# A change to a kernel

A Trainium2 kernel in raw Bass. Each change is traced through the code before it is run; then its result is given, and at the end why.

## The inputs

From the reference program:

~~~python
D_MODEL = 1024
BATCH = 1
SEQ = 512
DEPTH = 2
DEC_BATCH = 8
DEC_SEQ = 1
PAST_LEN = 256
PAGE_SIZE = 128
N_SUB = 3
POOL_WINDOWS = (2, 4, 8, 16)
POOL_GROUPS = 4
POOL_GROUP_DIM = D_MODEL // 16
POOL_WIDTH = POOL_GROUPS * POOL_GROUP_DIM
POOL_STATE = max(POOL_WINDOWS) - 1
HGRN_HEADS = 4
HGRN_K = 128
HGRN_V = D_MODEL // 16
HGRN_F_WIDTH = HGRN_HEADS * HGRN_K
HGRN_I_WIDTH = HGRN_HEADS * HGRN_V
HGRN_CHUNK = 64
F_FLOOR = 1e-30
N_HEADS = 8
N_KV_HEADS = 2
HEAD_DIM = 64
GROUP = N_HEADS // N_KV_HEADS
ATTN_WIDTH = N_HEADS * HEAD_DIM
KV_WIDTH = N_KV_HEADS * HEAD_DIM
IDX_HEADS = 4
IDX_DIM = 64
TOPK_MAX = 256
Q_BLOCK = 128
ROPE_THETA = 10000.0
ATTN_SCALE = HEAD_DIM ** -0.5
IDX_SCALE = (IDX_DIM * IDX_HEADS) ** -0.5
NEG_BIG = -1e30
N_BRANCH = 3
D_FF = 2816
EPS = 1e-6
IN_WIDTH = sum(IN_SPLITS)
kernel_name = 'hybrid_pool_hgrn2_dsa_macaron_step'
~~~

The reference program's inputs, by name, type and shape:

~~~text
x_prompt: float32 [1, 512, 1024]
x_sample: float32 [8, 1, 1024]
c_prompt: float32 [1, 1024]
c_sample: float32 [8, 1024]
cache_k: float32 [2, 20, 128, 2, 64]
cache_v: float32 [2, 20, 128, 2, 64]
cache_ki: float32 [2, 20, 128, 64]
page_table: int32 [8, 2]
state_pool: float32 [2, 8, 15, 256]
state_hgrn: float32 [2, 8, 4, 128, 64]
ada_w: float32 [2, 1024, 9216]
ada_b: float32 [2, 9216]
norm_g: float32 [2, 3, 1024]
ffn_wg: float32 [2, 2, 1024, 2816]
ffn_wu: float32 [2, 2, 1024, 2816]
ffn_wd: float32 [2, 2, 2816, 1024]
w_in: float32 [2, 1024, 5956]
pool_w: float32 [2, 4, 64, 64]
pool_scale: float32 [2, 256]
hgrn_lb: float32 [2, 512]
hgrn_onorm: float32 [2, 64]
q_norm: float32 [2, 64]
k_norm: float32 [2, 64]
w_ba: float32 [2, 256, 1024]
w_bb: float32 [2, 256, 1024]
w_bc: float32 [2, 512, 1024]
w_out: float32 [2, 1024, 1024]
~~~

## The kernel

This version passes the check below. Parts that the changes do not touch are left out, as marked.

~~~python
import numpy as np
import concourse.bass as bass
from concourse import mybir
from contextlib import ExitStack
F32 = mybir.dt.float32
F32R = mybir.dt.float32r
U32 = mybir.dt.uint32
I32 = mybir.dt.int32
ACT = mybir.ActivationFunctionType
ALU = mybir.AluOpType
AX = mybir.AxisListType
P = 128
DEPTH = 2
D_MODEL = 1024
KT = D_MODEL // P
SEQ = 512
NB = 8
COLS = SEQ + NB
HALF = COLS // 2
TT = SEQ // P
D_FF = 2816
UP = (12, 10)
assert sum(UP) * P == D_FF
N_SUB = 3
# ... lines 25 to 29 left out
NH, NKV, HD = 8, 2, 64
IDXH = 4
PAST = 256
PAGES = 2
# ... lines 34 to 43 left out
PRIMED = 1
SLOT = 2048
ROT = 15
CC = 1 + NB
SEGMENTS = []
for _f in (0, 1):
# ... lines 50 to 53 left out
    if _f == 0:
        SEGMENTS += [("token", 8, SLOT), ("hgrn", 4, SLOT), ("merge", 16, SLOT), ("out", 4, SLOT)]
SLOT0, _at = {}, 0
for _name, _n, _ in SEGMENTS:
    SLOT0[_name] = _at
# ... lines 59 to 65 stand in the diff
                  ("up10", 4 * UP[0]), ("down10", 2 * KT), ("up11", 4 * UP[1]), ("down11", 2 * KT)]:
    assert _at % 4 == 0
    MAIN0[_name] = _at
    _at += _n
LAYER_MAIN = _at
def slot_end(stage, s):
    if stage == "merge":
        return 24 * (s // 4) + (4, 8, 12, 24)[s % 4]
    return (s + 1) * {"do": 2, "to": 3}.get(stage[:2], 4)
# ... lines 75 to 77 left out
Y_HEADS = 4 + 3 + TT
STORES = 8
# ... lines 80 to 85 stand in the diff
        keys += [(l, "norm", 0, h) for h in (0, 1)] + [(l, "norm", 1, h) for h in (0, 1)]
        keys += [(l, "pooled", c) for c in (0, 1, 2)]
        keys += [(l, "ya", c, h) for c in (0, 1) for h in (0, 1)]
        keys += [(l, "rotT", t, part) for t in range(TT + 1) for part in (0, 1)]
        for hd in range(HH):
# ... lines 91 to 117 left out
def constants():
# ... lines 119 to 148 left out
    c["rope"] = rope.reshape(TT + 1, P, 2, HD).transpose(1, 0, 2, 3).astype(np.float32)
    row = np.zeros((NB, NB, P), np.float32)
    row[np.arange(NB), np.arange(NB)] = 1.0
    c["row_select"] = row
# ... lines 153 to 158 stand in the diff
    return {k: np.ascontiguousarray(v, dtype=np.float32) for k, v in c.items()}
def build(nc, d):
    ctx = ExitStack()
    with ctx:
        cursor = [16512]
        def sb(name, shape, dt=F32, at=None):
            size = 4 * int(np.prod(shape[1:]))
            if at is None:
                at = cursor[0]
                cursor[0] += -(-size // 32) * 32
            assert at + size <= 229368, (name, at + size)
            return nc.alloc_sbuf_tensor_at(name, list(shape), dt, offset=at)
        x = sb("x", [P, KT, COLS])
        h_hi = sb("h_hi", [P, KT, SEQ + P], F32R)
        h_lo = sb("h_lo", [P, KT, SEQ + P], F32R)
# ... lines 174 to 181 stand in the diff
        ident = sb("ident", [P, P])
        ones = sb("ones", [P, P])
        lb = sb("lb", [P, DEPTH, HH])
        lb_rest = sb("lb_rest", [P, DEPTH, HH])
# ... lines 186 to 191 left out
        gather_heads = sb("gather_heads", [NB * NH, NB])
        page_ids = sb("page_ids", [1, NB * PAGES], I32)
        x_tmp = sb("x_tmp", [P, NB])
        base = cursor[0]
        def area(name, shape, at, dt=F32):
            return sb(name, shape, dt, base + at)
        mid_hi = area("mid_hi", [P, UP[0], COLS], 0, F32R)
        mid_lo = area("mid_lo", [P, UP[0], COLS], 24960, F32R)
# ... lines 200 to 231 left out
        hf = area("hf", [P, COLS], 18720)
# ... lines 233 to 290 left out
        bank = [ctx.enter_context(nc.psum_tensor(f"bank{b}", [P, 512], F32)) for b in range(8)]
        ada_bank = bank[7]
        def sem(name):
            return ctx.enter_context(nc.semaphore(name))
        const_loaded = sem("const_loaded")
        x_loaded = sem("x_loaded")
        w_loaded = [sem(f"w_loaded{j}") for j in range(2)]
        head_split = [sem(f"head_split{j}") for j in range(2)]
# ... lines 299 to 306 stand in the diff
        side_taken = [sem(f"side_taken{b}") for b in range(3)]
        setup_done = sem("setup_done")
# ... lines 309 to 345 left out
        mrg_ready = sem("mrg_ready")
        mrg_hi_ready = sem("mrg_hi_ready")
        mrg_lo_ready = sem("mrg_lo_ready")
# ... lines 349 to 355 stand in the diff
            n = SIDE[key]
            return n, n % 3, n // 3
        def wait_main(eng, unit):
            eng.wait_ge(main_full, unit + 1)
        def wait_side(eng, *key):
            n, b, _ = side_unit(*key)
            eng.wait_ge(side_full, n + 1)
            return bank[4 + b], side_taken[b]
        def wait_side_taken(eng, *key):
            n, b, use = side_unit(*key)
            eng.wait_ge(side_taken[b], use + 1)
        def main_use(l, stage, r=0):
            return (LAYER_MAIN * l + MAIN0[stage]) // 4 + r
        def slot_use(l, stage, r=0):
            return (LAYER_SLOTS * l + SLOT0[stage]) // 2 + r
# ... lines 371 to 394 left out
        def _(sp):
            sp.dma_start(cond[:], d["cond"]).then_inc(const_loaded, 16)
            for k in range(2):
                sp.dma_start(x[:, 4 * k:4 * k + 4, :], d["x"][:, 4 * k:4 * k + 4, :]).then_inc(x_loaded, 16)
# ... lines 399 to 405 stand in the diff
                sp.dma_start(tile[:], src).then_inc(const_loaded, 16)
            sp.dma_start(onorm[:], d["hgrn_onorm"].partition_broadcast(P)).then_inc(const_loaded, 16)
# ... lines 408 to 414 stand in the diff
                use = slot_use(l, stage, r)
                sp.wait_ge(w_split[j], use + PRIMED)
                n = USED[stage]
                sp.dma_start(raw[j][:, 0:n],
                             d["w"][bass.ds(l * LAYER_SLOTS + SLOT0[stage] + 2 * r + j, 1), :, 0:n]
                             .rearrange("o p n -> p (o n)")).then_inc(w_loaded[j], 16)
            with sp.Fori(0, ADA_SLOTS // 2) as r:
                for j in range(2):
# ... lines 423 to 442 stand in the diff
            sp.wait_ge(stored, 16 * (2 + DEPTH * STORES))
        @block.gpsimd
        def _(pool):
            for semaphore in primed:
                pool.sem_inc(semaphore, PRIMED)
# ... lines 448 to 486 stand in the diff
                            wait_main(act, main_unit(l, stage, 8 * r + 4 * j + 2 * hf))
                            act.wait_ge(main_taken[2 * hf + 1], use + PRIMED)
                            s.activation(silu_g[:, hf, :], bank[2 * hf][:, 0:HALF], ACT.Silu)\
                             .then_inc(main_taken[2 * hf], 1)
# ... lines 491 to 499 stand in the diff
                    act.wait_ge(x_updated, x_updates(sub))
# ... lines 501 to 509 left out
                s.copy(h_hi[:, :, SEQ:COLS], h_s[:]).then_inc(h_hi_ready, 1)
# ... lines 511 to 522 left out
            def token_major(l):
                heads = {3: slice(0, 8, 2), 4: slice(1, 8, 2), 6: slice(10, 14)}
                for slot in range(8):
                    for u in range(3):
# ... lines 527 to 533 left out
                        if slot == 0:
                            s.copy(pool_u[:, tl, :], src).then_inc(done, 1)
                        elif slot == 1:
                            s.copy(h_i[:, tl, :], src).then_inc(done, 1)
                        elif slot == 2:
                            s.activation(h_g[:, tl, :], src, ACT.Silu).then_inc(done, 1)
                        elif slot in heads:
                            s.copy(rot[:, tl, heads[slot], :], src.rearrange("p t (h n) -> p t h n", n=HD)).then_inc(done, 1)
                        elif slot == 5:
                            s.copy(rot[:, tl, 8:10, :].rearrange("p t h n -> p t (h n)"), src[:, :, 0:P])
                            s.copy(vals[:, tl, :], src[:, :, P:2 * P]).then_inc(done, 1)
# ... lines 545 to 550 stand in the diff
            def pool_branch(l):
# ... lines 552 to 557 left out
                for c in range(2):
                    src, done = wait_side(act, l, "pooled", c)
                    s.copy(pooled[:, c, 0:SEQ], src[:, :]).then_inc(done, 1)
                src, done = wait_side(act, l, "pooled", 2)
                s.copy(pooled[:, :, SEQ:COLS], src[:, 0:2 * NB].rearrange("p (c n) -> p c n", c=2)).then_inc(done, 1)
                for c in range(2):
                    for hf in range(2):
                        src, _ = wait_side(act, l, "ya", c, hf)
# ... lines 566 to 582 left out
            def hgrn(l):
                for hd in range(HH):
                    use = main_use(l, "hgrn", hd)
                    if hd > 0:
                        wait_side_taken(act, l, "delta", hd - 1)
                        wait_side_taken(act, l, "level", hd - 1, LEVELS[-1])
                    for hf in range(2):
                        wait_main(act, main_unit(l, "hgrn", 4 * hd + hf))
                        s.copy(hq[:, half(hf)], bank[hf][:, 0:HALF]).then_inc(main_taken[hf], 1)
                    for hf in range(2):
# ... lines 593 to 598 stand in the diff
                    s.copy(h_o[:, 0:TT, hd, :], src[:, 0:TT * HV].rearrange("p (c n) -> p c n", c=TT)).then_inc(done, 1)
# ... lines 600 to 604 left out
                s.copy(h_o[0:NB, TT, :, :].rearrange("p h v -> p (h v)"), src[0:NB, 0:HIW]).then_inc(done, 1)
# ... lines 606 to 609 left out
                for c in range(3):
                    src, _ = wait_side(act, l, "ybT", c)
# ... lines 612 to 624 left out
            def prompt_attention(l, t):
# ... lines 626 to 635 left out
                src, _ = wait_side(act, l, "ycT", t)
                s.copy(yc_hi[:, :, t * P:(t + 1) * P], src[:, :].rearrange("p (c n) -> p c n", c=4)).then_inc(y_hi_ready, 1)
            def sample_attention(l, page_regs):
# ... lines 639 to 658 left out
                s.copy(wi_sel[:], src[0:NB * IDXH, 0:NB]).then_inc(done, 1)
                act.wait_ge(s_neg_ready, l + 1)
# ... lines 661 to 686 stand in the diff
                rotary(l)
                hgrn(l)
# ... lines 689 to 696 left out
                if page_regs is None:
                    page_regs = [act.value_load(page_ids[0:1, n:n + 1], min_val=0, max_val=d["cache_k"].shape[1] - 1)
# ... lines 699 to 707 stand in the diff
            steps = Chain(dve, vector_step)
# ... lines 709 to 715 stand in the diff
            dve.wait_ge(lb_exp, 2)
            link(v.tensor_tensor(lb_tmp[:, 2], lb_tmp[:, 0], lb_tmp[:, 1], ALU.add))
# ... lines 718 to 720 left out
            link(v.tensor_tensor(lb_tmp[:, 1], lb_tmp[:, 0], lb_tmp[:, 1], ALU.add))
# ... lines 722 to 738 stand in the diff
                if j3 != 1:
                    link(v.tensor_scalar(md[:, 16:24, :], md[:, 16:24, :], 0.5, None, ALU.mult))
# ... lines 741 to 748 left out
                v.tensor_tensor(h_s[:], h_s[:], md[:, 0:8, 1:CC], ALU.add).then_inc(scaled_ready, 1)
                for k in range(KT + 1):
# ... lines 751 to 754 left out
                    if k == 0:
                        dve.wait_ge(h_hi_ready, 9 * sub + 1)
                        dve.wait_ge(scaled_ready, 9 * sub + 1)
                        v.tensor_tensor(h_lo[:, :, SEQ:COLS], h_s[:], h_hi[:, :, SEQ:COLS].bitcast(F32),
                                        ALU.subtract).then_inc(h_lo_ready, 1)
                    else:
                        dve.wait_ge(h_hi_ready, 9 * sub + 1 + k)
# ... lines 762 to 768 stand in the diff
                            use = main_use(l, stage, 2 * r + j)
                            n = count0 + 4 * r + 2 * j + hf
                            wait_main(dve, main_unit(l, stage, 8 * r + 4 * j + 2 * hf + 1))
                            dve.wait_ge(main_taken[2 * hf], use + 1 + PRIMED)
                            v.tensor_tensor(prod[:, hf, :], silu_g[:, hf, :], bank[2 * hf + 1][:, 0:HALF],
                                            ALU.mult).then_inc(main_taken[2 * hf + 1], 1)
                            dve.wait_ge(main_taken[2 * hf + 1], use + 1 + PRIMED)
                            dve.wait_ge(mid_hi_ready, n + 1)
                            at = bass.ds(2 * r + j, 1)
# ... lines 778 to 787 stand in the diff
                with dve.Fori(0, slots // 2) as r:
                    steps.loop(r, links, slots // 2)
                    for n in range(tiles):
                        at = r * tiles + n
                        for hf in range(2):
                            b = (2 * n + hf) % 4
                            wait_main(dve, main_unit(l, stage, 2 * tiles * r + 2 * n + hf))
                            if hf == 0:
                                cols = slice(0, HALF)
                            else:
                                cols = slice(HALF, SEQ)
                                link(v.tensor_tensor(x_tmp[:], bank[b][:, SEQ - HALF:HALF],
                                                     md[:, bass.ds(at + 16, 1), 1:CC].rearrange("p o c -> p (o c)"),
                                                     ALU.mult))
                            xs = x[:, bass.ds(at, 1), cols].rearrange("p o n -> p (o n)")
                            v.scalar_tensor_tensor(out=xs, in0=bank[b][:, 0:cols.stop - cols.start],
                                                   scalar=md[:, bass.ds(at + 16, 1), 0:1].rearrange("p o c -> p (o c)"),
                                                   in1=xs, op0=ALU.mult, op1=ALU.add).then_inc(main_taken[b], 1)
                        xs = x[:, bass.ds(at, 1), SEQ:COLS].rearrange("p o n -> p (o n)")
                        v.tensor_tensor(xs, xs, x_tmp[:], ALU.add).then_inc(x_updated, 1)
                        dve.wait_ge(x_updated, x0 + at + 1)
                    steps.end()
# ... lines 810 to 846 left out
            def hgrn(l):
# ... lines 848 to 960 left out
            def prompt_attention(l, t):
# ... lines 962 to 987 left out
                v.tensor_tensor(yc_lo[:, :, t * P:(t + 1) * P], src[:, :].rearrange("p (c n) -> p c n", c=4),
# ... lines 989 to 996 stand in the diff
                v.memset(q_blk[:], 0.0)
# ... lines 998 to 1050 left out
            def merge(l):
                with dve.Fori(0, 4) as r:
                    steps.loop(r, 4, 4)
                    for n in range(2):
                        for hf in range(2):
                            for b in range(3):
                                g = 12 + 6 * n + 3 * hf + b
                                wait_main(dve, main_unit(l, "merge", 24 * r + g))
                                if b == 0:
                                    dve.wait_ge(main_taken[3], main_use(l, "merge", 6 * r + 3) + PRIMED)
                                last = v.tensor_tensor(part[:, b, :], gate_s[:, 3 * n + b, half(hf)],
                                                       bank[g % 4][:, 0:HALF], ALU.mult)
                                last.then_inc(main_taken[g % 4], 1)
                                dve.wait_ge(main_taken[g % 4], main_use(l, "merge", 6 * r + g // 4) + 1 + PRIMED)
                            link(v.tensor_tensor(part[:, 0, :], part[:, 0, :], part[:, 1, :], ALU.add))
                            v.tensor_tensor(part[:, 2, :], part[:, 0, :], part[:, 2, :], ALU.add).then_inc(mrg_ready, 1)
                            dve.wait_ge(mrg_ready, 16 * l + 4 * r + 2 * n + hf + 1 + PRIMED)
                            dve.wait_ge(mrg_hi_ready, 16 * l + 4 * r + 2 * n + hf + 1)
                            at = bass.ds(2 * r + n, 1)
                            v.tensor_tensor(mrg_lo[:, at, half(hf)].rearrange("p o n -> p (o n)"), part[:, 2, :],
# ... lines 1071 to 1092 stand in the diff
                        hgrn(l)
                        dve.wait_ge(causal_loaded, 16 * (l + 1))
# ... lines 1095 to 1104 left out
        def _(pe):
            mm = nc.tensor.matmul
            order = [0]
            def open_side(*key):
                n, b, use = side_unit(*key)
# ... lines 1110 to 1114 left out
            def product(out, blocks, ws, xs):
                (wh, wl), (xh, xl) = ws, xs
                for n, (wb, xb) in enumerate(blocks):
                    mm(out, wh(wb), xh(xb), start=(n == 0), stop=False)
                    mm(out, wl(wb), xh(xb), start=False, stop=False)
                    last = mm(out, wh(wb), xl(xb), start=False, stop=(n == len(blocks) - 1))
                return last
            def weights(j):
                def blk(tile):
                    return lambda n: tile[:, n * P:(n + 1) * P]
                return blk(w_hi[j]), blk(w_lo[j])
            def moving(hi, lo, hf):
                return (lambda k: hi[:, k, half(hf)]), (lambda k: lo[:, k, half(hf)])
            def wait_slot(l, stage, r, j):
# ... lines 1129 to 1143 stand in the diff
                for k in range(KT):
                    pe.wait_ge(squared, KT * sub + k + 1)
                    for hf in range(2):
                        last = mm(outs[hf][:, 0:HALF], ones[:], sq[:, k, half(hf)], start=(k == 0), stop=(k == KT - 1))
# ... lines 1148 to 1154 stand in the diff
                        use = main_use(l, stage, 2 * r + j)
                        for hf in range(2):
                            for which in range(2):
                                take_main(2 * hf + which, use)
# ... lines 1159 to 1176 stand in the diff
                    wait_slot(l, "token", r, j)
                    width = 256 if slot < 7 else HD + IDXH
                    for u in range(3):
                        unit = main_unit(l, "token", 3 * slot + u)
# ... lines 1181 to 1239 left out
            def hgrn(l):
# ... lines 1241 to 1307 left out
            def prompt_index(l, t):
                nk = (t + 1) * P
                for h in range(IDXH):
                    out = open_side(l, "index", t, h)
                    rows = slice((h % 2) * HD, (h % 2 + 1) * HD)
                    mm(out[:, 0:nk], rotT[rows, 5 + h // 2, t * P:(t + 1) * P], rotT[rows, 7, 0:nk],
# ... lines 1314 to 1319 stand in the diff
                        n, g = divmod(h, 4)
                        rows = slice(n * HD, (n + 1) * HD)
                        last = mm(out[:, 0:nk], rotT[rows, g, t * P:(t + 1) * P], rotT[rows, 4, 0:nk], start=True, stop=True)
                    elif kind == "probT":
# ... lines 1324 to 1327 left out
                    else:
                        wait_side_taken(pe, l, "probT", t, 2 * h)
                        wait_side_taken(pe, l, "probT", t, 2 * h + 1)
                        for i in range(2):
                            head = 2 * h + i
                            n = head // 4
                            for kb in range(t + 1):
# ... lines 1335 to 1348 stand in the diff
                    out = open_side(l, "kT_page", j)
# ... lines 1350 to 1399 left out
            def merge(l):
                wait_side_taken(pe, l, "s_oT")
                with pe.Fori(0, 4) as r:
# ... lines 1403 to 1412 left out
                    for n in range(2):
                        for hf in range(2):
                            for br, (first, count) in enumerate(((0, 2), (2, 2), (4, 4))):
# ... lines 1416 to 1418 left out
                                product(bank[g % 4][:, 0:HALF],
                                        [(n * KT + first + k, first + k - off) for k in range(count)],
                                        weights(1), moving(hi, lo, hf)).then_inc(main_full, 1)
                pe.wait_ge(mrg_lo_ready, 16 * (l + 1))
                with pe.Fori(0, 2) as r:
                    for j in range(2):
                        wait_slot(l, "out", r, j)
                        for a in range(2):
                            for hf in range(2):
                                b = 2 * a + hf
# ... lines 1429 to 1451 stand in the diff
                        rotary(l)
                        hgrn(l)
# ... lines 1454 to 1460 left out
def kernel(**inputs):
# ... lines 1462 to 1464 left out
    def blocks(w):
        k, n = w.shape
        return w.reshape(k // P, P, n // P, P).transpose(1, 2, 0, 3)
    def per_slot(w, tiles):
        p, n, k, _ = w.shape
        return w.reshape(p, n // tiles, tiles * k * P).transpose(1, 0, 2)
    w = np.zeros((DEPTH * LAYER_SLOTS, P, SLOT), np.float32)
    for l in range(DEPTH):
        at = LAYER_SLOTS * l
        w_in = a["w_in"][l]
        cuts = np.cumsum((256, 512, 512, 256, 256, 512, 128, 128, 256, 64, 4))
        u, hq, hf, hi, hg, aq, ak, av, iq, ik, iw, gl = np.split(w_in, cuts, axis=1)
        for f in (0, 1):
            g_b, u_b = blocks(a["ffn_wg"][l, f]), blocks(a["ffn_wu"][l, f])
            down = blocks(a["ffn_wd"][l, f])
            first = 0
# ... lines 1481 to 1487 left out
        token = [u, hi, hg, aq[:, 0:256], aq[:, 256:512], np.concatenate([ak, av], 1), iq,
# ... lines 1489 to 1499 left out
        for r in range(4):
            for q in range(3):
                w[s0 + 4 * r + q] = gates[:, 3 * r + q]
# ... lines 1503 to 1509 stand in the diff
        half = slice((g % 2) * POOL_G, (g % 2 + 1) * POOL_G)
        pool_w[:, half, g // 2, half] = a["pool_w"][:, g]
    gamma = np.ones((DEPTH, ROT, HD), np.float32)
# ... lines 1513 to 1571 left out
~~~

## The check

Each version is built for the chip and then run in the instruction-level simulator with its race detector on. The run must end, and the outputs must be finite and agree with the reference within bounds. A version can fail by a data race, a semaphore race, a deadlock, NaN or inf, wrong values, a read of memory that it has not written, or a refusal by the build. The simulator fills memory that was never written with NaN and refuses most reads of bytes that still belong to an earlier tile. The race detector takes semaphore waits and drains, with what follows from them, as order. Queue order serves between TensorE's matmuls and transposes, except in the row-tile case below; on another engine it does not order a compute instruction's write after an earlier compute instruction's read, whatever the distance. It also counts as data races, when nothing orders them, two engines on one PSUM bank and 32-partition quadrant, reads included; two matmuls from different row tiles of one tiling mode into one bank and quadrant; and two Pool instructions in which different Q7 cores both read or both write the same 16 partitions, the cores being counted from each operand's start partition. A wait on an engine's compute instruction covers its earlier compute instructions. Most reads of SBUF or PSUM bytes last written under another tensor's name are refused, padding included.

## Change 1, to the kernel above

~~~diff
--- before.py
+++ after.py
@@ -59,7 +59,11 @@
     _at += _n
 LAYER_SLOTS = _at
 USED = {name: used for name, _, used in SEGMENTS}
-ADA_SLOTS = 12
+SLOTS = {name: n for name, n, _ in SEGMENTS}
+ADA_CHUNKS = 4
+ADA_N = 384
+ADA_SLOTS = 2 * KT
+ADA_Q = ADA_N // P
 MAIN0, _at = {}, 0
 for _name, _n in [("up00", 4 * UP[0]), ("down00", 2 * KT), ("up01", 4 * UP[1]), ("down01", 2 * KT),
                   ("token", 24), ("hgrn", 16), ("merge", 96), ("out", 16),
@@ -80,6 +84,8 @@
 X_TILES = 5 * KT
 def x_updates(sub):
     return X_TILES * (sub // N_SUB) + (0, 2 * KT, 3 * KT)[sub % N_SUB]
+def mixer_adas(l):
+    return [sub for sub in (N_SUB * l + 2, N_SUB * l + 3) if sub < DEPTH * N_SUB]
 def side_order():
     keys = []
     for l in range(DEPTH):
@@ -153,6 +159,10 @@
     col = np.zeros((P, 2 * NB - 1), np.float32)
     col[:, NB - 1] = 1.0
     c["col_select"] = col
+    sel = np.zeros((ADA_CHUNKS, 32, ADA_CHUNKS, CC), np.float32)
+    for j in range(ADA_CHUNKS):
+        sel[j, np.arange(CC), j, np.arange(CC)] = 1.0
+    c["ada_select"] = sel.reshape(P, ADA_CHUNKS, CC)
     c["spread_idx"] = np.repeat(np.eye(NB, dtype=np.float32), IDXH, 1)
     c["spread_heads"] = np.repeat(np.eye(NB, dtype=np.float32), NH, 1)
     c["gather_heads"] = np.ascontiguousarray(c["spread_heads"].T)
@@ -174,8 +184,10 @@
         raw = [sb(f"raw{j}", [P, SLOT]) for j in range(2)]
         w_hi = [sb(f"w_hi{j}", [P, SLOT], F32R) for j in range(2)]
         w_lo = [sb(f"w_lo{j}", [P, SLOT], F32R) for j in range(2)]
-        ada_w = [sb(f"ada_w{j}", [P, 2, KT, P]) for j in range(2)]
-        mod = [sb(f"mod{j}", [P, 24, CC]) for j in range(2)]
+        ada_w = [sb(f"ada_w{j}", [P, ADA_CHUNKS, ADA_N]) for j in range(2)]
+        ada_row = sb("ada_row", [P, ADA_N])
+        mod = [sb(f"mod{j}", [P, 24, CC]) for j in range(N_SUB)]
+        ada_select = sb("ada_select", [P, ADA_CHUNKS, CC])
         ada_b = sb("ada_b", [P, DEPTH * N_SUB, 24])
         norm_g = sb("norm_g", [P, DEPTH * N_SUB, KT])
         cond = sb("cond", [P, KT, CC])
@@ -299,8 +311,10 @@
         w_split = [sem(f"w_split{j}") for j in range(2)]
         ada_loaded = [sem(f"ada_loaded{j}") for j in range(2)]
         ada_used = [sem(f"ada_used{j}") for j in range(2)]
+        ada_taken0 = sem("ada_taken0")
+        ada_row_ready = sem("ada_row_ready")
+        ada_turned = sem("ada_turned")
         ada_taken = sem("ada_taken")
-        slots_seen = sem("slots_seen")
         main_full = sem("main_full")
         main_taken = [sem(f"main_taken{b}") for b in range(4)]
         side_full = sem("side_full")
@@ -349,7 +363,7 @@
         vector_step = sem("vector_step")
         scalar_step = sem("scalar_step")
         table_ids = sem("table_ids")
-        primed = main_taken + w_split + ada_used + [ada_taken, mrg_ready]
+        primed = main_taken + w_split + ada_used + [mrg_ready]
         def main_unit(l, stage, n=0):
             return LAYER_MAIN * l + MAIN0[stage] + n
         def side_unit(*key):
@@ -399,7 +413,8 @@
             for name, tile in (("ada_b", ada_b), ("norm_g", norm_g), ("ident", ident), ("hgrn_lb", lb),
                                ("pool_scale", pool_scale), ("col_select", col_select),
                                ("spread_idx", spread_idx), ("spread_heads", spread_heads),
-                               ("gather_heads", gather_heads), ("page_table", page_ids)):
+                               ("gather_heads", gather_heads), ("page_table", page_ids),
+                               ("ada_select", ada_select)):
                 src = d[name]
                 if name == "spread_idx":
                     src = src.rearrange("b (c h) -> b c h", h=IDXH)
@@ -408,7 +423,7 @@
             def load_ada(sub, r, j):
                 use = sub * (ADA_SLOTS // 2) + r
                 sp.wait_ge(ada_used[j], use + PRIMED)
-                sp.dma_start(ada_w[j][:].rearrange("p a k n -> p (a k n)"),
+                sp.dma_start(ada_w[j][:].rearrange("p a n -> p (a n)"),
                              d["ada"][bass.ds(sub * ADA_SLOTS + 2 * r + j, 1)].rearrange("o p n -> p (o n)"))\
                   .then_inc(ada_loaded[j], 16)
             def load_w(l, stage, r, j):
@@ -423,20 +438,17 @@
                     load_ada(0, r, j)
             for l in range(DEPTH):
                 for stage, slots, _ in SEGMENTS:
-                    ada = None
-                    if stage == "up00":
-                        ada = N_SUB * l + 1
-                    elif stage == "up10" and l + 1 < DEPTH:
-                        ada = N_SUB * (l + 1)
+                    ada = {"down00": 0, "down01": ADA_SLOTS // 4}.get(stage)
                     if stage == "merge":
-                        with sp.Fori(0, ADA_SLOTS // 2) as r:
-                            for j in range(2):
-                                load_ada(N_SUB * l + 2, r, j)
+                        for sub in mixer_adas(l):
+                            with sp.Fori(0, ADA_SLOTS // 2) as r:
+                                for j in range(2):
+                                    load_ada(sub, r, j)
                     with sp.Fori(0, slots // 2) as r:
                         for j in range(2):
                             load_w(l, stage, r, j)
                             if ada is not None:
-                                load_ada(ada, r, j)
+                                load_ada(N_SUB * l + 1, ada + r, j)
             sp.wait_ge(x_updated, x_updates(DEPTH * N_SUB))
             for k in range(2):
                 sp.dma_start(d["y"][:, 4 * k:4 * k + 4, :], x[:, 4 * k:4 * k + 4, :]).then_inc(stored, 16)
@@ -448,39 +460,49 @@
             pool.memset(ones[:], 1.0).then_inc(setup_done, 1)
             pool.memset(h_hi[:, :, COLS:].bitcast(F32), 0.0).then_inc(setup_done, 1)
             pool.memset(h_lo[:, :, COLS:].bitcast(F32), 0.0).then_inc(setup_done, 1)
-            def split(j, use, n, filled):
-                pool.wait_ge(w_loaded[j], 16 * use + 16)
-                if filled is not None:
-                    pool.wait_ge(main_full, filled)
-                pool.sem_inc(slots_seen, 1)
-                pool.tensor_copy(w_hi[j][:, 0:n], raw[j][:, 0:n]).then_inc(head_split[j], 1)
-                pool.wait_ge(head_split[j], use + 1)
-                pool.tensor_tensor(w_lo[j][:, 0:n], raw[j][:, 0:n], w_hi[j][:, 0:n].bitcast(F32),
-                                   ALU.subtract).then_inc(w_split[j], 1)
-            before = [None, None]
             for l in range(DEPTH):
                 for stage, slots, n in SEGMENTS:
-                    first = LAYER_MAIN * l + MAIN0[stage]
-                    body = 4 if stage == "merge" else 2
-                    for s in range(body):
-                        split(s % 2, slot_use(l, stage, s // 2), n, before[s] if s < 2 else first + slot_end(stage, s - 2))
-                    per = slot_end(stage, body - 1)
-                    with pool.Fori(1, slots // body) as r:
-                        for s in range(body):
-                            split(s % 2, slot_use(l, stage, r * (body // 2) + s // 2), n,
-                                  first + per * r + slot_end(stage, s - 2))
-                    before = [first + slot_end(stage, slots - 2), first + slot_end(stage, slots - 1)]
+                    with pool.Fori(0, slots // 2) as r:
+                        for j in range(2):
+                            pool.wait_ge(head_split[j], slot_use(l, stage, r) + 1)
+                            pool.tensor_tensor(w_lo[j][:, 0:n], raw[j][:, 0:n], w_hi[j][:, 0:n].bitcast(F32),
+                                               ALU.subtract).then_inc(w_split[j], 1)
         @block.scalar
         def _(act):
             steps = Chain(act, scalar_step)
             s = nc.scalar
             load_sp = act.dma_start
-            act.wait_ge(const_loaded, 16 * 12)
+            act.wait_ge(const_loaded, 16 * 13)
             s.activation(cond[:], cond[:], ACT.Silu).then_inc(cond_ready, 1)
             act.wait_ge(lb_exp, 1)
             s.activation(lb_tmp[:, 0:2, :], lb_tmp[:, 0:2, :], ACT.Exp).then_inc(lb_exp, 1)
-            def ffn_up(l, stage, count0, tiles):
-                with act.Fori(0, tiles // 2) as r:
+            def head(l, stage, r, j, filled):
+                act.wait_ge(w_loaded[j], 16 * (slot_use(l, stage, r) + 1))
+                if filled is not None:
+                    act.wait_ge(main_full, filled)
+                n = USED[stage]
+                s.copy(w_hi[j][:, 0:n], raw[j][:, 0:n]).then_inc(head_split[j], 1)
+            stages = [(l, name, n) for l in range(DEPTH) for name, n, _ in SEGMENTS]
+            def head_after(l, stage, slot):
+                filled = LAYER_MAIN * l + MAIN0[stage] + slot_end(stage, slot)
+                at = [i for i, (l_, name, _) in enumerate(stages) if (l_, name) == (l, stage)][0]
+                ahead = slot + 2
+                if ahead >= stages[at][2]:
+                    ahead -= stages[at][2]
+                    at += 1
+                if at < len(stages):
+                    head(stages[at][0], stages[at][1], ahead // 2, ahead % 2, filled)
+            def down(l, stage):
+                first = LAYER_MAIN * l + MAIN0[stage]
+                per = slot_end(stage, 0)
+                with act.Fori(0, SLOTS[stage] // 2 - 1) as r:
+                    for j in range(2):
+                        head(l, stage, r + 1, j, first + per * (2 * r + j + 1))
+                for slot in (SLOTS[stage] - 2, SLOTS[stage] - 1):
+                    head_after(l, stage, slot)
+            def ffn_up(l, stage, tiles):
+                first = LAYER_MAIN * l + MAIN0[stage]
+                def turn(r, last):
                     for j in range(2):
                         for hf in range(2):
                             use = main_use(l, stage, 2 * r + j)
@@ -491,9 +513,16 @@
                             act.wait_ge(main_taken[2 * hf + 1], use + 1 + PRIMED)
                             s.copy(mid_hi[:, bass.ds(2 * r + j, 1), half(hf)].rearrange("p o n -> p (o n)"),
                                    prod[:, hf, :]).then_inc(mid_hi_ready, 1)
+                        if last:
+                            head_after(l, stage, 2 * r + j)
+                        else:
+                            head(l, stage, r + 1, j, first + 4 * (2 * r + j + 1))
+                with act.Fori(0, tiles // 2 - 1) as r:
+                    turn(r, False)
+                turn(tiles // 2 - 1, True)
             def norm(sub):
                 l, j3 = divmod(sub, N_SUB)
-                md = mod[sub % 2]
+                md = mod[sub % N_SUB]
                 if sub == 0:
                     act.wait_ge(x_loaded, 32)
                 else:
@@ -545,6 +574,7 @@
                         else:
                             s.copy(rot[:, tl, 14, :], src[:, :, 0:HD])
                             s.copy(wi[:, tl, :], src[:, :, HD:HD + IDXH]).then_inc(done, 1)
+                    head_after(l, "token", slot)
             def last_token_unit(eng, l, n=23):
                 unit = main_unit(l, "token", n)
                 eng.wait_ge(main_taken[unit % 4], unit // 4 + 1 + PRIMED)
@@ -593,6 +623,7 @@
                         wait_main(act, main_unit(l, "hgrn", 4 * hd + 2 + hf))
                         s.activation(hf_t[:, half(hf)], bank[2 + hf][:, 0:HALF], ACT.Sigmoid)\
                          .then_inc(main_taken[2 + hf], 1)
+                    head_after(l, "hgrn", hd)
                     src, done = wait_side(act, l, "kbT", hd)
                     s.copy(kbT[:], src[:, :].rearrange("p (c n) -> p c n", c=TT)).then_inc(done, 1)
                     src, done = wait_side(act, l, "o", hd)
@@ -661,26 +692,41 @@
                 s.activation(prob_s[:], prob_s[:], ACT.Exp, scale=ATTN_SCALE, bias=st_s[:, 1:2],
                              accum_out=st_s[:, 2:3]).then_inc(s_probs_ready, 1)
             def merge(l):
-                with act.Fori(0, 4) as r:
+                first = LAYER_MAIN * l + MAIN0["merge"]
+                def turn(r, last):
+                    def next_head(slot):
+                        if last:
+                            head_after(l, "merge", 4 * r + slot)
+                        else:
+                            ahead = slot + 2
+                            head(l, "merge", 2 * r + ahead // 2, ahead % 2, first + 24 * r + slot_end("merge", slot))
                     for g in range(12):
                         tile, hf = divmod(g, 2)
-                        use = main_use(l, "merge", 6 * r + g // 4)
                         wait_main(act, main_unit(l, "merge", 24 * r + g))
                         if g == 0:
                             act.wait_ge(mrg_ready, 16 * l + 4 * r + PRIMED)
                         s.activation(gate_s[:, tile, half(hf)], bank[g % 4][:, 0:HALF], ACT.Sigmoid)\
                          .then_inc(main_taken[g % 4], 1)
+                        if g % 4 == 3:
+                            next_head(g // 4)
                     for n in range(2):
                         for hf in range(2):
                             act.wait_ge(mrg_ready, 16 * l + 4 * r + 2 * n + hf + 1 + PRIMED)
                             s.copy(mrg_hi[:, bass.ds(2 * r + n, 1), half(hf)].rearrange("p o n -> p (o n)"),
                                    part[:, 2, :]).then_inc(mrg_hi_ready, 1)
+                    next_head(3)
+                with act.Fori(0, 3) as r:
+                    turn(r, False)
+                turn(3, True)
             hf_t = hf
             page_regs = None
+            for j in range(2):
+                head(0, "up00", 0, j, None)
             for l in range(DEPTH):
                 norm(N_SUB * l)
-                ffn_up(l, "up00", 0, UP[0])
-                ffn_up(l, "up01", 0, UP[1])
+                for p_ in range(2):
+                    ffn_up(l, f"up0{p_}", UP[p_])
+                    down(l, f"down0{p_}")
                 norm(N_SUB * l + 1)
                 token_major(l)
                 pool_branch(l)
@@ -699,9 +745,11 @@
                                  for n in range(NB * PAGES)]
                 sample_attention(l, page_regs)
                 merge(l)
+                down(l, "out")
                 norm(N_SUB * l + 2)
-                ffn_up(l, "up10", 0, UP[0])
-                ffn_up(l, "up11", 0, UP[1])
+                for p_ in range(2):
+                    ffn_up(l, f"up1{p_}", UP[p_])
+                    down(l, f"down1{p_}")
         @block.vector
         def _(dve):
             v = nc.vector
@@ -709,7 +757,7 @@
             link = steps.link
             def bc(ap, shape):
                 return ap.to_broadcast(shape)
-            dve.wait_ge(const_loaded, 16 * 12)
+            dve.wait_ge(const_loaded, 16 * 13)
             link(v.tensor_tensor(lb_tmp[:, 2], lb[:, 0], lb[:, 1], ALU.max))
             link(v.tensor_tensor(lb_tmp[:, 0], lb[:, 0], lb_tmp[:, 2], ALU.subtract))
             v.tensor_tensor(lb_tmp[:, 1], lb[:, 1], lb_tmp[:, 2], ALU.subtract).then_inc(lb_exp, 1)
@@ -722,17 +770,21 @@
             link(v.tensor_tensor(lb[:, 0], lb_tmp[:, 0], lb_tmp[:, 0], ALU.subtract))
             link(v.tensor_tensor(lb[:, 1], lb_tmp[:, 1], lb_tmp[:, 0], ALU.subtract))
             link(v.tensor_scalar(lb_rest[:], lb[:], -1.0, 1.0, ALU.mult, ALU.add))
-            def take_ada(sub, r, j):
-                dve.wait_ge(ada_used[j], sub * (ADA_SLOTS // 2) + r + 1 + PRIMED)
-                at = 4 * r + 2 * j
-                v.tensor_tensor(mod[sub % 2][:, bass.ds(at, 2), :],
-                                ada_bank[:, 0:2 * CC].rearrange("p (a c) -> p a c", a=2),
-                                bc(ada_b[:, sub, bass.ds(at, 2)].unsqueeze(2), [P, 2, CC]),
-                                ALU.add).then_inc(ada_taken, 1)
+            def ada_rows(sub, hh):
+                dve.wait_ge(ada_used[1], (ADA_SLOTS * sub + KT * (hh + 1)) // 2 + PRIMED)
+                v.tensor_copy(ada_row[:], ada_bank[:, 0:ADA_N]).then_inc(ada_row_ready, 1)
+            def ada_take(sub, hh):
+                dve.wait_ge(ada_turned, 2 * sub + hh + 1)
+                src = ada_bank[:, ADA_N:ADA_N + ADA_Q * ADA_CHUNKS * CC]
+                tiles = "p (a h q) -> p h q a"
+                v.tensor_tensor(mod[sub % N_SUB][:].rearrange("p (a h q) c -> p h q a c", h=2, q=ADA_Q)[:, hh],
+                                src.rearrange("p (q a c) -> p q a c", q=ADA_Q, a=ADA_CHUNKS),
+                                bc(ada_b[:, sub, :].rearrange(tiles, h=2, q=ADA_Q)[:, hh].unsqueeze(3),
+                                   [P, ADA_Q, ADA_CHUNKS, CC]), ALU.add).then_inc(ada_taken, 1)
             def norm(sub):
                 l, j3 = divmod(sub, N_SUB)
-                md = mod[sub % 2]
-                dve.wait_ge(ada_taken, ADA_SLOTS * (sub + 1) + PRIMED)
+                md = mod[sub % N_SUB]
+                dve.wait_ge(ada_taken, 2 * (sub + 1))
                 link(v.scalar_tensor_tensor(out=md[:, 8:16, :], in0=md[:, 8:16, :], scalar=1.0,
                                             in1=bc(norm_g[:, sub, :].unsqueeze(2), [P, KT, CC]),
                                             op0=ALU.add, op1=ALU.mult))
@@ -762,7 +814,7 @@
                         v.scalar_tensor_tensor(out=h_lo[:, k - 1, 0:SEQ], in0=scaled[:, k - 1, :],
                                                scalar=md[:, k - 1, 0:1], in1=h_hi[:, k - 1, 0:SEQ].bitcast(F32),
                                                op0=ALU.add, op1=ALU.subtract).then_inc(h_lo_ready, 1)
-            def ffn_up(l, stage, ada, tiles, count0):
+            def ffn_up(l, stage, tiles, count0):
                 with dve.Fori(0, tiles // 2) as r:
                     for j in range(2):
                         for hf in range(2):
@@ -778,10 +830,8 @@
                             v.tensor_tensor(mid_lo[:, at, half(hf)].rearrange("p o n -> p (o n)"), prod[:, hf, :],
                                             mid_hi[:, at, half(hf)].rearrange("p o n -> p (o n)").bitcast(F32),
                                             ALU.subtract).then_inc(mid_lo_ready, 1)
-                        if ada is not None:
-                            take_ada(ada, r, j)
             def residual(l, stage, sub, per_slot, slots):
-                md = mod[sub % 2]
+                md = mod[sub % N_SUB]
                 tiles = per_slot * 2
                 x0 = x_updates(sub) + (KT if stage in ("down01", "down11") else 0)
                 links = tiles
@@ -989,8 +1039,10 @@
                                 yc_hi[:, :, t * P:(t + 1) * P].bitcast(F32), ALU.subtract).then_inc(done, 1)
                 if t + 1 < TT:
                     make_mask(t + 1)
-                for n in range(3 * t, 3 * t + 3):
-                    take_ada(N_SUB * l + 2, n // 2, n % 2)
+                sub, hh = N_SUB * l + 2 + t // 2, t % 2
+                if sub in mixer_adas(l):
+                    ada_rows(sub, hh)
+                    ada_take(sub, hh)
             def sample_attention(l):
                 v.tensor_copy(rotT_s[:], rotT[:, :, SEQ:COLS]).then_inc(rotT_copied, 1)
                 dve.wait_ge(rotT_copied, l + 1)
@@ -1071,22 +1123,25 @@
                                             mrg_hi[:, at, half(hf)].rearrange("p o n -> p (o n)").bitcast(F32),
                                             ALU.subtract).then_inc(mrg_lo_ready, 1)
                     steps.end()
-            with dve.Fori(0, ADA_SLOTS // 2) as r:
-                for j in range(2):
-                    take_ada(0, r, j)
+            v.memset(ada_bank[:], 0.0).then_inc(ada_taken0, 1)
+            for hh in range(2):
+                ada_rows(0, hh)
+                ada_take(0, hh)
             mids = 0
             for l in range(DEPTH):
                 for f in range(2):
                     sub = N_SUB * l + 2 * f
                     norm(sub)
-                    following = sub + 1 if sub + 1 < DEPTH * N_SUB else None
-                    ffn_up(l, f"up{f}0", following, UP[0], mids)
-                    mids += 2 * UP[0]
-                    residual(l, f"down{f}0", sub, 1, KT)
-                    ffn_up(l, f"up{f}1", None, UP[1], mids)
-                    mids += 2 * UP[1]
-                    residual(l, f"down{f}1", sub, 1, KT)
+                    for p_ in range(2):
+                        ffn_up(l, f"up{f}{p_}", UP[p_], mids)
+                        mids += 2 * UP[p_]
+                        if f == 0 and p_ == 1:
+                            ada_take(sub + 1, 0)
+                        residual(l, f"down{f}{p_}", sub, 1, KT)
+                        if f == 0:
+                            ada_rows(sub + 1, p_)
                     if f == 0:
+                        ada_take(sub + 1, 1)
                         norm(sub + 1)
                         ya_tails(l)
                         rotary(l)
@@ -1129,15 +1184,24 @@
                 pe.wait_ge(w_split[j], slot_use(l, stage, r) + 1 + PRIMED)
             def take_main(b, use):
                 pe.wait_ge(main_taken[b], use + PRIMED)
-            def ada(sub, r, j):
-                n = sub * (ADA_SLOTS // 2) + r
-                pe.wait_ge(ada_loaded[j], 16 * n + 16)
-                pe.wait_ge(ada_taken, 2 * n + j + PRIMED)
-                for a in range(2):
-                    for k in range(KT):
-                        last = mm(ada_bank[:, a * CC:(a + 1) * CC], ada_w[j][:, a, k, :], cond[:, k, :],
-                                  start=(k == 0), stop=(k == KT - 1))
+            def ada(sub, n):
+                j, k = n % 2, n % KT
+                pe.wait_ge(ada_loaded[j], 16 * (ADA_SLOTS * sub // 2 + n // 2 + 1))
+                if sub + n == 0:
+                    pe.wait_ge(ada_taken0, 1)
+                elif k == 0:
+                    pe.wait_ge(ada_taken, 2 * sub + n // KT)
+                for a in range(ADA_CHUNKS):
+                    last = mm(ada_bank[32 * a:32 * a + CC, 0:ADA_N], cond[:, k, :], ada_w[j][:, a, :],
+                              start=(k == 0), stop=(k == KT - 1))
                 last.then_inc(ada_used[j], 1)
+            def ada_turn(sub, hh):
+                pe.wait_ge(ada_row_ready, 2 * sub + hh + 1)
+                for q in range(ADA_Q):
+                    at = ADA_N + q * ADA_CHUNKS * CC
+                    last = mm(ada_bank[:, at:at + ADA_CHUNKS * CC], ada_row[:, q * P:(q + 1) * P],
+                              ada_select[:].rearrange("p a c -> p (a c)"), start=True, stop=True)
+                last.then_inc(ada_turned, 1)
             def norm(sub):
                 l, j3 = divmod(sub, N_SUB)
                 outs = [open_side(l, "norm", j3, hf) for hf in range(2)]
@@ -1148,7 +1212,7 @@
                         if k == KT - 1:
                             last.then_inc(side_full, 1)
                 pe.wait_ge(h_lo_ready, 9 * (sub + 1))
-            def ffn_up(l, stage, sub_ada, tiles):
+            def ffn_up(l, stage, tiles):
                 with pe.Fori(0, tiles // 2) as r:
                     for j in range(2):
                         wait_slot(l, stage, r, j)
@@ -1159,18 +1223,22 @@
                                 product(bank[2 * hf + which][:, 0:HALF], [(which * KT + k, k) for k in range(KT)],
                                         (lambda n: weights(j)[0](n), lambda n: weights(j)[1](n)),
                                         moving(h_hi, h_lo, hf)).then_inc(main_full, 1)
-                        if sub_ada is not None:
-                            ada(sub_ada, r, j)
-            def down(l, stage, tiles, mids):
+            def down(l, stage, tiles, mids, ada_sub, hh):
                 pe.wait_ge(mid_lo_ready, mids)
-                with pe.Fori(0, KT // 2) as r:
-                    for j in range(2):
-                        wait_slot(l, stage, r, j)
-                        use = main_use(l, stage, r)
-                        for hf in range(2):
-                            take_main(2 * j + hf, use)
-                            product(bank[2 * j + hf][:, 0:HALF], [(k, k) for k in range(tiles)], weights(j),
-                                    moving(mid_hi, mid_lo, hf)).then_inc(main_full, 1)
+                def slot(r, j):
+                    wait_slot(l, stage, r, j)
+                    for hf in range(2):
+                        take_main(2 * j + hf, main_use(l, stage, r))
+                        product(bank[2 * j + hf][:, 0:HALF], [(k, k) for k in range(tiles)], weights(j),
+                                moving(mid_hi, mid_lo, hf)).then_inc(main_full, 1)
+                if ada_sub is None:
+                    with pe.Fori(0, KT // 2) as r:
+                        for j in range(2):
+                            slot(r, j)
+                else:
+                    for n in range(KT):
+                        slot(n // 2, n % 2)
+                        ada(ada_sub, KT * hh + n)
             def token_major(l):
                 for slot in range(8):
                     j, r = slot % 2, slot // 2
@@ -1314,6 +1382,7 @@
                        start=True, stop=True).then_inc(side_full, 1)
             def prompt_attention(l, t):
                 nk = (t + 1) * P
+                sub, hh = N_SUB * l + 2 + t // 2, t % 2
                 for kind, h in attention_order():
                     out = open_side(l, kind, t, h)
                     if kind == "logits":
@@ -1335,14 +1404,16 @@
                                 last = mm(out[:, i * HD:(i + 1) * HD], probT[head % 4][:, kb, :],
                                           vals[:, kb, n * HD:(n + 1) * HD], start=(kb == 0), stop=(kb == t))
                     last.then_inc(side_full, 1)
+                    if kind == "logits" and sub in mixer_adas(l):
+                        ada(sub, KT * hh + h)
                 out = open_side(l, "ycT", t)
                 wait_side_taken(pe, l, "pv", t, NH // 2 - 1)
                 for c in range(4):
                     last = nc.tensor.transpose(out[:, c * P:(c + 1) * P],
                                                o_tok[:, 2 * c:2 * c + 2, :].rearrange("p a n -> p (a n)"), ident[:])
                 last.then_inc(side_full, 1)
-                for n in range(3 * t, 3 * t + 3):
-                    ada(N_SUB * l + 2, n // 2, n % 2)
+                if sub in mixer_adas(l):
+                    ada_turn(sub, hh)
             def sample_attention(l):
                 pe.wait_ge(pages_loaded, 16 * 3 * NB * PAGES * (l + 1))
                 for j in range(4):
@@ -1429,23 +1500,26 @@
                                 take_main(b, main_use(l, "out", 2 * r + j))
                                 product(bank[b][:, 0:HALF], [(a * KT + k, k) for k in range(KT)], weights(j),
                                         moving(mrg_hi, mrg_lo, hf)).then_inc(main_full, 1)
-            pe.wait_ge(const_loaded, 16 * 12)
+            pe.wait_ge(const_loaded, 16 * 13)
             pe.wait_ge(cond_ready, 1)
             pe.wait_ge(setup_done, 3)
-            with pe.Fori(0, ADA_SLOTS // 2) as r:
-                for j in range(2):
-                    ada(0, r, j)
+            for n in range(ADA_SLOTS):
+                ada(0, n)
+                if n % KT == KT - 1:
+                    ada_turn(0, n // KT)
             mids = 0
             for l in range(DEPTH):
                 for f in range(2):
                     sub = N_SUB * l + 2 * f
-                    following = sub + 1 if sub + 1 < DEPTH * N_SUB else None
                     norm(sub)
                     for p_ in range(2):
-                        ffn_up(l, f"up{f}{p_}", following if p_ == 0 else None, UP[p_])
+                        ffn_up(l, f"up{f}{p_}", UP[p_])
                         mids += 2 * UP[p_]
-                        down(l, f"down{f}{p_}", UP[p_], mids)
+                        if f == 0 and p_ == 1:
+                            ada_turn(sub + 1, 0)
+                        down(l, f"down{f}{p_}", UP[p_], mids, sub + 1 if f == 0 else None, p_)
                     if f == 0:
+                        ada_turn(sub + 1, 1)
                         norm(sub + 1)
                         token_major(l)
                         pool_branch(l)
@@ -1503,7 +1577,8 @@
             w[s0 + 4 * r + 3] = branches[:, r]
         s0 = at + SLOT0["out"]
         w[s0:s0 + 4] = per_slot(blocks(a["w_out"][l]), 2)
-    ada = np.concatenate([per_slot(blocks(a["ada_w"][l]), 2) for l in range(DEPTH)])
+    ada = a["ada_w"].reshape(DEPTH, KT, P, N_SUB, ADA_CHUNKS, 2, ADA_N).transpose(0, 3, 5, 1, 2, 4, 6)
+    ada = ada.reshape(DEPTH * N_SUB * ADA_SLOTS, P, ADA_CHUNKS * ADA_N)
     tokens = np.concatenate([a["x_prompt"][0], a["x_sample"][:, 0]])
     pool_w = np.zeros((DEPTH, P, 2, P), np.float32)
     for g in range(4):
~~~

### Trace

1. Hunks, in order.
- Constants: `ADA_CHUNKS`=4, `ADA_N`=384, `ADA_SLOTS`=16, `ADA_Q`=3, `SLOTS`; helper `mixer_adas`; input `ada_select`.
- SBUF: `ada_w` reshaped, `ada_row` and `ada_select` added, `mod` grown to three.
- Semaphores: `ada_taken0`, `ada_row_ready`, `ada_turned` added, `slots_seen` removed, `ada_taken` no longer primed.
- SP: one more constant; ada loads moved to `down00`/`down01`, and up to two subs of ada loads (`mixer_adas(l)`) put before the `merge` weights.
- Pool: keeps only the `w_lo` subtraction.
- Act: takes over the `w_hi` copies (`head`, `head_after`, `down`) inside its own stages.
- DVE: `ada_rows`, `ada_take` replace `take_ada`.
- PE: `ada` writes rows at partitions 32a of bank 7; `ada_turn` transposes them into columns 384 and up.
- Host: `ada` repacked.

2. Space. `ada_w` goes from 8192 to 6144 bytes per buffer, saving 4096. `ada_row` adds 1536, the third `mod` 864, `ada_select` 144 (160 padded). The total falls. Closed.

3. Are the new PSUM writes sound? `ada_bank[32 * a:32 * a + CC, 0:ADA_N]` has start partitions 0, 32, 64, 96 and 384 columns, inside one bank. The Trainium skill (PSUM page) says `first_mm` clears the bits of the bank for the quadrants written, so the four chunks accumulate independently over k=0..7. The contraction is 128 partitions for each, so no differing row tiles arise. Rows 9..31 of each quadrant come from `v.memset(ada_bank[:], 0.0).then_inc(ada_taken0, 1)`, which PE awaits for sub 0, n 0. `ada_turn` ends at column 384+108=492 and never writes columns 0..383, so those rows stay zero and `ada_row` is finite. Closed.

4. Ada handshake. For sub 0, hh 0, DVE waits for `ada_used[1]` >= 8//2+1 = 5, which is n=1,3,5,7 plus the priming. For sub 1, hh 1 the target is (16+16)//2+1 = 17, and 16 odd slots plus 1 meets it. `ada_turn` waits for `ada_row_ready` 2*sub+hh+1; `ada_take` waits for the same number on `ada_turned`. The next accumulation begins with `pe.wait_ge(ada_taken, 2 * sub + n // KT)`: sub 1 n 8 needs 3, given by sub 0 twice and sub 1 hh 0. `ada_row` is rewritten only after `ada_take` has waited for PE's reads. Sub order is 0,1,2,3,4,5. Closed by the `ada_taken` wait.

5. `mod` reuse. Sub 3 is written into `mod[0]` during layer 0's mixer; sub 0 ended earlier on DVE, and sub 1 still uses `mod[1]`. No overlap.

6. Weight buffers. Act's `head` writes `w_hi[j]` after `w_loaded[j]`, whose DMA waited for `w_split[j]`; so Pool's previous read of `w_hi[j]` is over. PE's previous reads are covered by `act.wait_ge(main_full, filled)`. Pool waits for `head_split[j]`, so the `w_lo` write inherits that order. Closed as to races.

7. Does Act's in-order stream now hold up anything in the FFN? In `up00`, after slot 2r+j, Act waits for main_full first+4*(2r+j+1), which PE reaches with no further Act result beyond those already issued. In `down00`, SP issues `load_w` then `load_ada(1, r, j)`; r=1, j=0 needs `ada_used[0]` >= 8+1+1 = 10, raised by `ada(1, 0)` right after PE's slot 0. For r=3 it needs n=4 and 5, reached before slots 6 and 7 finish. The loads of `up01` therefore come out. `down01` similarly: PE's n=8 waits for `ada_take(sub + 1, 0)`, which DVE does before the residual. Closed.

8. Token stage. `head_after(l, "token", 6)` and slot 7 roll over to hgrn slots 0 and 1. SP loads hgrn directly after token, with no ada between. Closed.

9. The hgrn stage on Act. `SEGMENTS` gives hgrn 4 slots, followed by merge. For hd=0 and 1, `head_after` reaches hgrn slots 2 and 3. For hd=2: `ahead` = 4, `ahead >= stages[at][2]`, so `ahead` = 0 and `at` moves to merge. Act then runs `head(l, "merge", 0, 0, filled)`, whose first line is `act.wait_ge(w_loaded[j], 16 * (slot_use(l, stage, r) + 1))`: it wants the merge weight of slot 0 loaded. Can SP have loaded it by then?

10. SP in layer 0 at `stage == "merge"`: `for sub in mixer_adas(l)` gives subs 2 and 3, each with eight trips of two loads, all before `load_w(l, "merge", 0, 0)`. Load of sub 2, r=0, j=0 has use 16 and wants `ada_used[0]` >= 17; subs 0 and 1 gave 8 each plus the priming, so it passes. At r=1 the use is 17 and the target 18, which requires `ada(2, 0)` on PE. The last, sub 3 r=7, requires `ada(3, 12)` and `ada(3, 13)`.

11. Where does PE issue those? Only in `prompt_attention`: `if kind == "logits" and sub in mixer_adas(l): ada(sub, KT * hh + h)`, with sub 2 at t=0,1 and sub 3 at t=2,3. Merge slot 0 can be loaded only once logits of t=3 are well under way on PE.

12. Can PE get there while Act sits in hgrn hd=2? After `head_after(l, "hgrn", hd)` come Act's `wait_side(act, l, "kbT", hd)` and the copy that releases it, then the `h_o` copy. Those for hd=2 and 3 do not happen. On PE `hgrn(l)` follows `rotary(l)`; the attention calls are not in the printed lines before hgrn, and their call lines are left out. Act also calls `prompt_attention` itself, and the printed order on Act puts `rotary(l)` and `hgrn(l)` straight after `pool_branch(l)`. The side banks rotate by `n % 3`, so an untaken `kbT` bank blocks reuse; the body of `open_side` is left out. Independently, Act takes `ycT` and its other side units of each t only after hgrn, so attention through t=3 cannot proceed without it.

13. The ring is thus: Act in hgrn waits for `w_loaded[0]` of merge slot 0; SP waits for `ada_used[0]` = 18 before issuing it; PE raises that only in prompt attention, which stands behind Act's remaining hgrn copies. Before the change the Pool made this wait in its own `split` stream, so Act was free. The other engine that could help, Pool, now waits for `head_split`, which Act gives. Nothing breaks the ring.

14. Other places. Merge's `head` calls in `turn(r, False)`: slot 3 of r=0 waits for first+24, which PE reaches after `mrg` use of slots; it is never reached. The host `ada` reshape orders sub, half, k, partition, chunk, column, which agrees with slot n=8*hh+k and with tile a*6+h*3+q in `ada_take`.

15. Weighing. Races, PSUM use and space close. The cycle of step 13 stands on every schedule in layer 0. The forecast is a deadlock: the run stops with Act, SP and PE waiting on one another.

Verdict before the run: it deadlocks (chance of passing: 4 in 100).

### Result

The version deadlocked.

~~~text
DeadlockException: Deadlock detected!
simulate(): machine quiescent with 28 timeline(s) still parked — deadlock:
  core 0 I-1136: parked on SemWait { wait: SyncWait { sync_type: semaphore, id: 104, ant_name: Some("head_split0"), wait_mode: sem_ge_reg, wait_value: None, wait_reg: Some("Pool_tmp_1133") }, receive_overhead_ns: 35 }
  core 0 I-12915: parked on SemWait { wait: SyncWait { sync_type: semaphore, id: 122, ant_name: Some("side_taken0"), wait_mode: sem_ge_imm, wait_value: Some(18), wait_reg: None }, receive_overhead_ns: 29 }
  core 0 I-1906: parked on SemWait { wait: SyncWait { sync_type: semaphore, id: 102, ant_name: Some("w_loaded0"), wait_mode: sem_ge_imm, wait_value: Some(416), wait_reg: None }, receive_overhead_ns: 4 }
  core 0 I-20758: parked on SemWait { wait: SyncWait { sync_type: semaphore, id: 110, ant_name: Some("ada_used0"), wait_mode: sem_ge_reg, wait_value: None, wait_reg: Some("SP_tmp_430") }, receive_overhead_ns: 0 }
  core 0 I-5445: parked on SemWait { wait: SyncWait { sync_type: semaphore, id: 121, ant_name: Some("side_full"), wait_mode: sem_ge_imm, wait_value: Some(53), wait_reg: None }, receive_overhead_ns: 7 }
[cut]
~~~

## Trying a fix

Step 13 has the ring. `w_loaded0` >= 416 = 16 * 26 is Act's wait for merge slot 0; `ada_used0` parks SP, `head_split0` Pool. The rest of the message is cut. SP must load merge slots 0 and 1 before the ada loads; repairing SP's order keeps Act's prefetch.

~~~diff
--- before.py
+++ after.py
@@ -441,9 +441,11 @@
                     ada = {"down00": 0, "down01": ADA_SLOTS // 4}.get(stage)
                     if stage == "merge":
+                        for j in range(2):
+                            load_w(l, stage, 0, j)
                         for sub in mixer_adas(l):
                             with sp.Fori(0, ADA_SLOTS // 2) as r:
                                 for j in range(2):
                                     load_ada(sub, r, j)
-                    with sp.Fori(0, slots // 2) as r:
+                    with sp.Fori(1 if stage == "merge" else 0, slots // 2) as r:
                         for j in range(2):
                             load_w(l, stage, r, j)
~~~

Merge slots 0 and 1 wait only for `w_split` of hgrn slots 2 and 3, whose heads Act issues at hd=0 and 1. Act can then finish hgrn and reach attention, where PE frees the ada buffers. Merge slot 2 is wanted only afterwards. Each slot is still loaded once and the counts stay. The SBUF total is unchanged. The remaining risk is a later fault in the mixer's ada turns or in layer 1, which the first run never reached. Chance of passing: 83 in 100.

The patched version passed the check.

The run confirms that the ring is gone and that nothing behind it, in the mixer's ada turns or in layer 1, fails the check; the patched version was not run on a chip. The patch cures the fault and keeps the whole change. The ada loads of `mixer_adas(l)` now queue behind two weight loads that wait for the splits of hgrn slots 2 and 3. The printed code shows no other place to mend.

## Why change 1 failed

Each engine's stream stops at its own `wait_ge`, so a load issued by SP comes no earlier than every wait ahead of it in SP's stream. The rule comes from the in-order streams that the code writes for each engine. Before the change, Pool made the weight wait in its own `split` stream, and Act could go on through hgrn to attention while Pool stood. A chip would hang as well: the waits are in the program.

The trace in hindsight. Steps 9 to 11, which hold, decided it, and the result settles the ring of step 13. Recounted: use 16 wants 17, met by 8 + 8 + 1; the last pair of loads for sub 3 needs `ada(3, 12)` and `ada(3, 13)`, at t=3. Step 12 leaned partly on left-out lines, the attention calls and the body of `open_side`, and said so. The trace named no second fault, and the pass of the patched version shows none that the check can find.

To carry over. When a prefetch moves into an in-order compute stream, find each wait there for a prefetched load, above all where it crosses into the next stage, and check whether the loader queues that load behind transfers that need later work of the same stream, directly or through another engine.
